# A change to a kernel

A Trainium2 kernel in raw Bass. Each change is traced through the code before it is run; then its result is given, and at the end why.

## The inputs

From the reference program:

~~~python
D_MODEL = 1024
BATCH = 1
SEQ = 512
DEPTH = 2
N_A_LAYERS = DEPTH // 2
N_B_LAYERS = DEPTH - N_A_LAYERS
M_EXPAND = 2
M_D_INNER = M_EXPAND * D_MODEL
M_HEADDIM = 64
M_HEADS = M_D_INNER // M_HEADDIM
M_GROUPS = 4
M_D_STATE = 128
M_D_CONV = 4
M_CHUNK = 128
M_CONV_DIM = M_D_INNER + 2 * M_GROUPS * M_D_STATE
M_IN_DIM = 2 * M_D_INNER + 2 * M_GROUPS * M_D_STATE + M_HEADS
SB_HEAD_DIM = 64
SB_HEADS = D_MODEL // SB_HEAD_DIM
SB_WIDTH = SB_HEADS * SB_HEAD_DIM
SB_BLOCK = 128
EPS = 1e-6
DEPTH_2 = 1
CHUNK = 64
PLE_DIM = 256
A_HEADS = 4
A_DK = 128
A_DV = 128
A_WIDTH = A_HEADS * A_DV
B_HEADS = 8
B_HD = 64
B_WIDTH = B_HEADS * B_HD
B_LEFT_CHUNKS = 8
B_BAND = (B_LEFT_CHUNKS + 1) * CHUNK
MAX_REL = 128
N_REL = 2 * MAX_REL + 1
D_FF = ((8 * D_MODEL // 3 + 255) // 256) * 256
IN_SIZES = (A_HEADS * A_DK, A_HEADS * A_DK, A_WIDTH, A_WIDTH,
            B_WIDTH, B_WIDTH, B_WIDTH,
            D_MODEL, D_MODEL)
D_IN = sum(IN_SIZES)
_drawn_inputs = setup_inputs
def setup_inputs(seed=0):
    out = dict(first_inputs(seed))
    for name, value in second_inputs(seed + 1).items():
        if name != "x":
            out[name + "_2"] = value
    return out
def setup_inputs(seed=0):
    import zlib
    import numpy as np
    out = dict(_drawn_inputs(seed))
    spreads = {}
    factors = {'ada_b': 4.221,
     'm_conv_b': 8.0,
     'm_d': 2.723,
     'm_norm_g': 3.727,
     'kv_ada_b': 8.0,
     'kv_norm_g': 7.299,
     'norm_mix_g_2': 7.525,
     'hgrn_onorm_g_2': 8.0,
     'attn_qnorm_g_2': 8.0,
     'attn_knorm_g_2': 8.0,
     'attn_rel_bias_2': 6.792,
     'norm_ffn_g_2': 7.11,
     'norm_ple_g_2': 64.0,
     'p_2': 3.873,
     'w_ple_gate_2': 5.779,
     'w_ple_proj_2': 3.864}
    for name, (base, spread) in spreads.items():
        noise = np.random.default_rng([zlib.crc32(name.encode()), seed]).standard_normal(out[name].shape)
        drawn = base * np.exp(spread * noise) if base else spread * noise
        out[name] = __import__('jax').numpy.asarray(drawn.astype(out[name].dtype))
    for name, factor in factors.items():
        out[name] = (out[name] * factor).astype(out[name].dtype)
    return out
~~~

## The kernel

This version passes the check below. Parts that the changes do not touch are left out, as marked.

~~~python
from contextlib import ExitStack
import numpy as np
import concourse.bass as bass
from concourse import mybir
F32 = mybir.dt.float32
F32R = mybir.dt.float32r
U8 = mybir.dt.uint8
ALU = mybir.AluOpType
ACT = mybir.ActivationFunctionType
AX = mybir.AxisListType.X
S = 512
D = 1024
EPS = 1e-6
NB = D // 128
def _cols(name, c0, n, k0=0, kb=8):
    return (name, k0, kb, ((c0, n),))
def weight_plan():
    plan = [(("m_in_w", 0, 8, ((5120, 32), (0, 96))), [("dt", 0)])]
    for g in range(4):
        plan.append((("m_in_w", 0, 8, ((4096 + 128 * g, 128), (4608 + 128 * g, 128))),
                     [("cv", 6 * g), ("cv", 6 * g + 1)]))
        for i in range(2):
            plan.append((_cols("m_in_w", 2048 + 512 * g + 256 * i, 256),
                         [("cv", 6 * g + 2 + 2 * i), ("cv", 6 * g + 3 + 2 * i)]))
        for i in range(2):
            plan.append((_cols("m_in_w", 512 * g + 256 * i, 256), [("z", 4 * g + 2 * i), ("z", 4 * g + 2 * i + 1)]))
# ... lines 27 to 32 stand in the diff
        plan.append((_cols("kv_w", 1024 + 256 * i, 256), [("v", 2 * i), ("v", 2 * i + 1)]))
    for i in range(4):
        plan.append((_cols("sb_in_w", 256 * i, 256), [("q", 2 * i), ("q", 2 * i + 1)]))
    for i in range(4):
        plan.append((_cols("sb_in_w", 1024 + 256 * i, 256), [("sz", 2 * i), ("sz", 2 * i + 1)]))
    for i in range(4):
        plan.append((_cols("sb_out_w", 256 * i, 256), [("so", 2 * i), ("so", 2 * i + 1)]))
    for i, kind in enumerate(("hq", "hq", "hf", "hf", "hi", "hi", "hg", "hg", "qb", "qb", "kb", "kb", "vb", "vb")):
# ... lines 41 to 49 left out
    for i in range(4):
        plan.append((_cols("w_out_2", 256 * i, 256), [("wo", 2 * i), ("wo", 2 * i + 1)]))
    for i in range(11):
        plan.append((_cols("w_ffn_gate_2", 256 * i, 256), [("fg", 2 * i), ("fg", 2 * i + 1)]))
        plan.append((_cols("w_ffn_up_2", 256 * i, 256), [("fu", 2 * i), ("fu", 2 * i + 1)]))
    for i in range(4):
# ... lines 56 to 62 stand in the diff
def chunk_words(spec):
    return spec[2] * sum(n for _, n in spec[3])
VEC = [("c", 8), ("ada_b", 48), ("norm_g", 16), ("conv_w", 96), ("conv_b", 24), ("m_d", 16),
       ("m_norm_g", 16), ("kv_ada_b", 16), ("kv_norm_g", 8), ("final_g", 8), ("mix_g", 8),
       ("lb", 4), ("onorm", 1), ("qn", 1), ("kn", 1), ("ffn_g", 8), ("ple_g", 8), ("dtb", 1), ("alog", 1)]
# ... lines 68 to 74 left out
VOFF, VLEN = offsets(VEC)
# ... lines 76 to 79 left out
    def wait_ge(self, sem, value):
        if value > 0 and self.made.get(id(sem), 0) < value:
            self.made[id(sem)] = value
            self.e.wait_ge(sem, value)
class Own:
    def __init__(self, sem):
        self.sem, self.n = sem, 0
# ... lines 87 to 92 left out
def run(gen):
    for _ in gen:
        pass
# ... lines 96 to 116 left out
def take(gen, n):
    for _ in range(n):
        next(gen)
        yield
def idle(n):
# ... lines 122 to 130 stand in the diff
        for k in ks:
            q = lo[k % 2]
# ... lines 133 to 136 left out
HH_AT, HL_AT = h_table()
SQ_AT = {"x": 0, "y0": 8, "y1": 12, "y2": 16, "y3": 20, "out": 24, "so": 32, "wo": 48, "fd": 56}
SA_AT = {"x": 0, "y0": 6, "y1": 8, "y2": 10, "y3": 12, "out": 14, "so": 20, "wo": 32, "fd": 38}
SUM_AT = {"x": 1, "y0": 2, "y1": 3, "y2": 4, "y3": 5, "out": 6, "so2": 7, "so": 8, "wo": 9, "fd": 10}
OFF_PAIRS = [(0, 1), (2, 3), (0, 2), (1, 2), (0, 3), (1, 3)]
def program(nc, wstream, astream, tstream, crow, vec, con, masks, xT, pT, rbx, out, scratch, pscr):
    ctx = ExitStack()
    sbt = lambda n, shape, dt=F32, c=ctx: c.enter_context(nc.sbuf_tensor(n, shape, dt))
    sem = lambda n: ctx.enter_context(nc.semaphore(n))
    raw = sbt("raw", [128, 2, 2048])
    whi = sbt("whi", [128, 2, 2048], F32R)
    wlo = sbt("wlo", [128, 2, 2048], F32R)
    X = sbt("X", [128, NB, S])
    HH = sbt("HH", [128, NB, S], F32R)
    HL = sbt("HL", [128, NB, S], F32R)
    cv = sbt("cv", [128, VLEN])
    cc = sbt("cc", [128, CLEN])
    ada = sbt("ada", [128, 64])
    G1 = sbt("G1", [128, 32])
    cact = sbt("cact", [128, 8])
    SR = sbt("SR", [128, 2, S])
    SQ, R = SR[:, 0, :], SR[:, 1, :]
    TT3 = sbt("tmp", [128, 3, S])
    T = [TT3[:, i, :] for i in range(3)]
# ... lines 161 to 165 left out
    dense = [ctx.enter_context(nc.psum_tensor(f"bank{i}", [128, S], F32)) for i in range(3)]
    zz, tt = (ctx.enter_context(nc.psum_tensor(n, [128, 2, S], F32)) for n in ("zz", "tt"))
    aux = [zz[:, 0, :], zz[:, 1, :], tt[:, 0, :], tt[:, 1, :], ctx.enter_context(nc.psum_tensor("bank7", [128, S], F32))]
# ... lines 169 to 175 left out
    Y = sbt("Y", [128, 16, S], F32, ph)
# ... lines 177 to 196 left out
    ph.close()
    ph = ExitStack()
    KT = sbt("KT", [128, NB, S], F32, ph)
# ... lines 200 to 205 stand in the diff
    below = sbt("below", [128, 16, S], F32, ph)
    SH = sbt("SH", [128, NB, S], F32R, ph)
    SL = sbt("SL", [128, NB, S], F32R, ph)
    ph.close()
    phc.close()
    ph = ExitStack()
    WH = sbt("WH", [128, 8, S], F32R, ph)
# ... lines 213 to 223 left out
    GG = sbt("GG", [128, 4, S], F32, ph2)
# ... lines 225 to 234 left out
    ph3 = ExitStack()
# ... lines 236 to 239 left out
    ph3 = ExitStack()
# ... lines 241 to 244 left out
    WL = sbt("WL", [128, 8, S], F32R, ph)
# ... lines 246 to 249 left out
    pstage = [sbt(f"pst{i}", [128, S], F32, ph) for i in range(3)]
# ... lines 251 to 254 left out
    vcol = lambda name: cv[:, VOFF[name][0]:VOFF[name][0] + VOFF[name][1]]
# ... lines 256 to 262 left out
    l_vec, l_con, l_x = sem("l_vec"), sem("l_con"), sem("l_x")
# ... lines 264 to 267 left out
    l_pw, l_out = [sem(f"l_pw{i}") for i in range(3)], sem("l_out")
    s_hi, s_lo, s_blk, s_part, s_hh = sem("s_hi"), sem("s_lo"), sem("s_blk"), sem("s_part"), sem("s_hh")
    s_hl = {"V": sem("s_hlv"), "G": sem("s_hlg")}
    s_res = sem("s_res")
    s_sq, s_sqa, s_sum, s_rr, s_gain, s_xn = (sem(n) for n in ("s_sq", "s_sqa", "s_sum", "s_rr", "s_gain", "s_xn"))
    s_sc, s_sg, s_c, s_aw, s_am, s_ada, s_mv, s_cp, s_ct, s_cc, l_cr = (
        sem(n) for n in ("s_sc", "s_sg", "s_c", "s_aw", "s_am", "s_ada", "s_mv", "s_cp", "s_ct", "s_cc", "l_cr"))
    s_dtx, s_dte, s_dt, s_acm, s_tk, s_u0 = (
        sem(n) for n in ("s_dtx", "s_dte", "s_dt", "s_acm", "s_tk", "s_u0"))
    s_u, s_q, s_th, s_fin = (sem(n) for n in ("s_u", "s_q", "s_th", "s_fin"))
    s_tx, s_btp, s_cbp, s_ts, s_to, s_yd = (sem(n) for n in ("s_tx", "s_btp", "s_cbp", "s_ts", "s_to", "s_yd"))
    s_xd, s_cb, s_xw, s_m, s_tyo, s_st, s_dsk, s_y, s_yn = (
        sem(n) for n in ("s_xd", "s_cb", "s_xw", "s_m", "s_tyo", "s_st", "s_dsk", "s_y", "s_yn"))
    s_sel, s_we, s_wex, s_ee, s_bt, s_ea = (sem(n) for n in ("s_sel", "s_we", "s_wex", "s_ee", "s_bt", "s_ea"))
# ... lines 282 to 288 stand in the diff
        sem(n) for n in ("s_lbe", "s_lb", "s_hq", "s_hs", "s_hk", "s_hgl", "s_ad", "s_grow", "s_hi1", "s_hgt", "s_hg"))
    s_off, s_ho, s_hoc, s_osq, s_osum, s_or, s_on, s_oah, s_oal = (
        sem(n) for n in ("s_off", "s_ho", "s_hoc", "s_osq", "s_osum", "s_or", "s_on", "s_oah", "s_oal"))
# ... lines 292 to 294 left out
        sem(n) for n in ("s_bq", "s_bs", "s_bm", "s_be", "s_bp", "s_btr", "s_bt2", "s_bv", "s_bo", "s_obh", "s_obl"))
    s_fgt, s_fg, s_fu, s_fh, s_fl, s_wbm, s_ppm, s_pp, s_pg, s_px = (
        sem(n) for n in ("s_fgt", "s_fg", "s_fu", "s_fh", "s_fl", "s_wbm", "s_ppm", "s_pp", "s_pg", "s_px"))
    own_v, own_a = Own(sem("s_own_v")), Own(sem("s_own_a"))
    plan = weight_plan()
    starts = list(np.cumsum([0] + [128 * chunk_words(spec) for spec, _ in plan]))
    ring, at, done_at, chunk_of = [], {}, [], {}
# ... lines 302 to 318 left out
    blk_done = lambda kind, idx: at[kind, idx] + 1
    bank_of = lambda kind, idx: dense[at[kind, idx] % 3]
    res_at = {("out", i): i + 1 for i in range(32)}
    res_at |= {("so", i): 33 + i for i in range(8)} | {("wo", i): 41 + i for i in range(8)} | {("fd", i): 49 + i for i in range(8)}
    def bank_read(kind, idx):
        if kind in ("out", "so", "wo", "fd"):
            return s_res, res_at[kind, idx]
        if kind == "z":
# ... lines 327 to 333 stand in the diff
            return aslot[:, :], l_slot[0], 16 * (h + 2)
        n = (h - 24) % 8
# ... lines 336 to 342 left out
    def conv_dst(hb):
# ... lines 344 to 350 left out
        return Y[:, 4 * g + i - 6, :]
    rows_of = lambda a: 3 - a % 4
    width = lambda a: 128 * (rows_of(a) + 1)
    att = lambda a, hi: W[:, 2 * (a % 4):2 * (a % 4) + 2, 0:hi]
    keeps = flat(W[:, 8:14, :])[:, 0:4 * (S + 1)].rearrange("p (a s) -> p a s", a=4)
# ... lines 356 to 363 stand in the diff
    s_fl2 = {"V": s_fl, "G": sem("s_flg")}
    pp_at = lambda n: 16 * (5 if n else 29)
# ... lines 366 to 371 left out
    def _(e):
        w = Once(e)
        def chunk(i):
# ... lines 375 to 378 left out
            w.wait_ge(s_hi, i - 1)
            w.wait_ge(s_lo, i - 1)
            e.dma_start(raw[:, i % 2, 0:n], src).then_inc(l_raw[i % 2], 16)
        def behind(kind, idx):
            chunk(chunk_of[kind, idx] + 2)
# ... lines 384 to 419 left out
        first = in_proj(0)
        run(take(first, 16))
        weave((first, 60), (ada_blocks(0, 4, 1, 24), 16))
# ... lines 423 to 434 stand in the diff
                yield from idle(16 if i4 else 9)
            for i4 in range(4):
# ... lines 437 to 439 left out
        for kind in ("q", "sz", "so"):
# ... lines 441 to 444 left out
        for kind in ("hq", "hf", "hi", "hg", "qb", "kb", "vb"):
# ... lines 446 to 475 left out
        for i4 in range(4):
            behind("wo", 2 * i4)
# ... lines 478 to 495 stand in the diff
                w.wait_ge(s_blk, blk_done("fd", 7))
                w.wait_ge(l_pw[0], 48)
                w.wait_ge(l_pw[1], 48)
                w.wait_ge(l_pw[2], 32)
                e.dma_start(PP[:, n, :], pscr[n]).then_inc(l_slot[n], 16)
            for n in (2 * i4, 2 * i4 + 1):
                w.wait_ge(s_px, n + 1)
                e.dma_start(out[128 * n:128 * n + 128, :], X[:, n, :]).then_inc(l_out, 16)
        w.wait_ge(l_out, 128)
    @blk.tensor
    def _(e):
        w = Once(e)
        def h_ready(stage):
            def ready(k):
                w.wait_ge(s_hh, HH_AT[stage, k])
                q, n = HL_AT[stage, k]
                w.wait_ge(s_hl[q], n)
            return ready
# ... lines 514 to 518 left out
        def blocks(i, names, js, ncols, ready, hi, lo, kb0=0, first=True, last=True):
            kb = plan[i][0][2]
            wh = whi[:, i % 2, 0:kb * ncols].rearrange("p (k n) -> p k n", k=kb)
            wl = wlo[:, i % 2, 0:kb * ncols].rearrange("p (k n) -> p k n", k=kb)
            w.wait_ge(s_hi, i + 1)
            w.wait_ge(s_lo, i + 1)
# ... lines 525 to 527 left out
            for k in range(kb):
                ready(kb0 + k)
                for b, j in zip(names, js):
                    o, c = bank_of(*b)[:, :], slice(128 * j, 128 * j + 128)
                    e.matmul(o, wh[:, k, c], hi[:, kb0 + k, :], start=first and k == 0, stop=False)
                    e.matmul(o, wh[:, k, c], lo[:, kb0 + k, :], start=False, stop=False)
# ... lines 534 to 539 stand in the diff
                x.then_inc(s_part, 1)
        def block(kind, idx, stage, j=None, ncols=256):
            yield from blocks(chunk_of[kind, idx], [(kind, idx)], (idx % 2 if j is None else j,), ncols,
                              h_ready(stage), *streams(stage))
        def both(kind, idx, stage):
            yield from blocks(chunk_of[kind, idx], [(kind, idx), (kind, idx + 1)], (0, 1), 256, h_ready(stage), *streams(stage))
        def tok_half(kind, idx, half, stage):
            i = chunk_of[kind, idx]
            tb = 2 * (idx % 2) + half
            wh, wl = (t[:, i % 2, :].rearrange("p (k n) -> p k n", k=8) for t in (whi, wlo))
            o, ts = bank_of(kind, idx)[:, 256 * half:256 * half + 256], slice(128 * tb, 128 * tb + 128)
            w.wait_ge(s_hi, i + 1)
            w.wait_ge(s_lo, i + 1)
            if half == 0:
                bank_free(kind, idx)
            for k in range(8):
                h_ready(stage)(k)
                e.matmul(o, HH[:, k, ts], wh[:, k, :], start=(k == 0), stop=False)
# ... lines 558 to 564 stand in the diff
            w.wait_ge(l_con, 16)
            w.wait_ge(s_sqa, sqa or SA_AT[name] + {"y": 2}.get(name[0], 6))
            e.matmul(bank[:, :], ones, acc[:, :], start=True, stop=False)
            w.wait_ge(s_sq, sq or SQ_AT[name] + {"y": 4}.get(name[0], 8))
            e.matmul(bank[:, :], ones, q, start=False, stop=True).then_inc(s_sum, 1)
# ... lines 570 to 645 left out
        first, chunks = in_proj(0), ssd()
# ... lines 647 to 655 left out
        x.then_inc(s_blk, 1)
# ... lines 657 to 664 left out
        def out_proj(g):
            yield
            for n in range(8):
                yield from blocks(chunk_of["out", 8 * g + n], [("out", 8 * g + n)], (n % 4,), 512,
                                  h_ready(f"out{g}"), HH, HL, 4 * (g % 2))
                yield
# ... lines 671 to 677 stand in the diff
                    yield from both(kind, 0, stage)
                    yield
# ... lines 680 to 743 left out
        first = both("hq", 0, "in2")
# ... lines 745 to 885 left out
        first = both("fg", 0, "ffn")
# ... lines 887 to 896 left out
        def f_ready(k):
            w.wait_ge(s_fh, k + 1)
            w.wait_ge(s_fl2["VG"[k % 2]], k // 2 + 1)
        for i4 in range(4):
            for c in range(3):
# ... lines 902 to 923 stand in the diff
        w = Once(e)
        def own(ins):
            ins.then_inc(own_v.sem, 1)
            w.wait_ge(own_v.sem, own_v.up())
        def gain(dst, g, scale, count):
            e.scalar_tensor_tensor(dst, scale, 1.0, g, ALU.add, ALU.mult).then_inc(s_gain, 1)
            w.wait_ge(s_gain, count)
        def normed(stage, k, gains, t=0):
            if k > 2:
                w.wait_ge(s_hh, HH_AT[stage, k - 3])
                q, n = HL_AT[stage, k - 3]
                w.wait_ge(s_hl[q], n)
            e.scalar_tensor_tensor(T[k % 3][:, :], X[:, k, :], gains[:, k:k + 1], R[:, :], ALU.mult, ALU.mult).then_inc(s_xn, 1)
        def low_shifted(stage, k, shift):
            w.wait_ge(s_hh, HH_AT[stage, k])
            e.scalar_tensor_tensor(HL[:, k, :], T[k % 3][:, :], shift[:, k:k + 1], HH[:, k, :].bitcast(F32),
                                   ALU.add, ALU.subtract).then_inc(s_hl["V"], 1)
        def low(stage, k, src):
            w.wait_ge(s_hh, HH_AT[stage, k])
            hi, lo = streams(stage)
            e.tensor_tensor(lo[:, k, :], src, hi[:, k, :].bitcast(F32), ALU.subtract).then_inc(s_hl["V"], 1)
        def low_gained(stage, k, src, gain):
            w.wait_ge(s_hh, HH_AT[stage, k])
            hi, lo = streams(stage)
            e.scalar_tensor_tensor(lo[:, k, :], src, gain, hi[:, k, :].bitcast(F32), ALU.mult, ALU.subtract).then_inc(s_hl["V"], 1)
# ... lines 949 to 965 left out
        def rest(i):
            if i == len(plan):
                return
            n = chunk_words(plan[i][0])
            w.wait_ge(l_raw[i % 2], 16 * (i // 2 + 1))
            w.wait_ge(s_hi, i + 1)
            if i > 1:
                used, v = done_at[i - 2]
                w.wait_ge(used, v)
            e.tensor_tensor(wlo[:, i % 2, 0:n], raw[:, i % 2, 0:n], whi[:, i % 2, 0:n].bitcast(F32),
                            ALU.subtract).then_inc(s_lo, 1)
        def behind(kind, idx):
            rest(chunk_of[kind, idx] + 1)
# ... lines 979 to 1069 left out
        def ssd():
            for u in range(-1, 19):
# ... lines 1072 to 1101 left out
                if 0 <= u < 16:
# ... lines 1103 to 1110 left out
                    elif c < 3:
# ... lines 1112 to 1114 left out
                        e.tensor_tensor(ST[:, :, :], ST[:, :, :], heads(aux[4][:, :]), ALU.add).then_inc(s_st, 1)
                if g > 0 and c == 0:
                    w.wait_ge(s_fin, 10 * g)
                    for q in range(4):
                        n = 4 * (g - 1) + q
                        e.scalar_tensor_tensor(Y[:, n, :], XS[(g - 1) % 2][:, q, :], 0.5, Y[:, n, :],
                                               ALU.mult, ALU.mult).then_inc(s_y, 1)
                yield
                if u < 15:
# ... lines 1124 to 1127 left out
                    if cv_ < 3:
                        w.wait_ge(s_wex, 1)
                        w.wait_ge(s_xd, u + 2)
                        w.wait_ge(s_ts, 3 * gv + cv_)
# ... lines 1132 to 1138 stand in the diff
                    for n in range(4 * g - 4, 4 * g):
                        e.scalar_tensor_tensor(Y[:, n, :], Y[:, n, :], cv[:, o + n:o + n + 1], R,
                                               ALU.mult, ALU.mult).then_inc(s_yn, 1)
                yield
        first, chunks = in_proj(0), ssd()
        run(take(first, 16))
        bank = bank_of("tk", 0)
        w.wait_ge(s_blk, blk_done("tk", 0))
# ... lines 1147 to 1153 left out
        e.scalar_tensor_tensor(cbc[:, :], flat(E[1][:, :, :]), 1.0, cbc[:, :], ALU.add, ALU.mult).then_inc(s_cc, 1)
# ... lines 1155 to 1159 left out
        def residual(kind, idx, k, gate=None):
            i = res_at[kind, idx]
            w.wait_ge(s_blk, blk_done(kind, idx))
            w.wait_ge(s_res, i - 8)
            if gate is None:
# ... lines 1165 to 1170 stand in the diff
            x.then_inc(s_res, 1)
        def out_proj(g):
# ... lines 1173 to 1175 left out
            for n in range(8):
                if n % 4 == 2:
# ... lines 1178 to 1183 stand in the diff
        def norm_shifted(stage, gains, shift):
            for k in range(8):
                normed(stage, k, gains)
# ... lines 1187 to 1192 stand in the diff
        w.wait_ge(s_res, 32)
        norm_shifted("kv", G1[:, 8:16], ada[:, 24:32])
# ... lines 1195 to 1505 left out
        fg = vcol("ffn_g")
# ... lines 1507 to 1519 left out
            e.tensor_tensor(FL[:, n, :], T[n % 3][:, :], FH[:, n, :].bitcast(F32), ALU.subtract).then_inc(s_fl2["V"], 1)
        behind("fg", 0)
        w.wait_ge(s_rr, SUM_AT["wo"])
        for i11 in range(11):
            for n in (2 * i11, 2 * i11 + 1):
                w.wait_ge(s_blk, blk_done("fg", n))
                w.wait_ge(s_fg, n - 2)
                e.tensor_tensor(pstage[n % 3][:, :], bank_of("fg", n)[:, :], R, ALU.mult).then_inc(s_fgr, 1)
                if n % 2 == 0 and n > 0:
                    behind("fg", n)
            for n in (2 * i11, 2 * i11 + 1):
                q = T[n % 3][:, :]
                w.wait_ge(s_fgt, n + 1)
                w.wait_ge(s_fgr, n + 1)
                e.scalar_tensor_tensor(q, q, 1.0, pstage[n % 3][:, :], ALU.add, ALU.mult).then_inc(s_fg, 1)
            for n in (2 * i11, 2 * i11 + 1):
                q = T[n % 3][:, :]
                w.wait_ge(s_blk, blk_done("fu", n))
                w.wait_ge(s_fg, n + 1)
                e.scalar_tensor_tensor(q, q, 0.5, bank_of("fu", n)[:, :], ALU.mult, ALU.mult).then_inc(s_fu, 1)
# ... lines 1540 to 1575 stand in the diff
        def own(ins):
            ins.then_inc(own_a.sem, 1)
            w.wait_ge(own_a.sem, own_a.up())
        def high(i):
            if i == len(plan):
# ... lines 1581 to 1586 left out
            e.activation(whi[:, i % 2, 0:n], raw[:, i % 2, 0:n], ACT.Copy).then_inc(s_hi, 1)
        def behind(kind, idx):
            high(chunk_of[kind, idx] + 1)
        def rsqrt(bank, count, dst):
            w.wait_ge(s_c, 1)
            own(e.activation(dst, bank, ACT.Ln, scale=1.0 / count, bias=eps_ap))
            return e.activation(dst, dst, ACT.Exp, scale=-0.5)
# ... lines 1594 to 1599 left out
        def square(src, dst, scale=1.0):
# ... lines 1601 to 1611 left out
        def high_of(src, k):
            e.activation(HH[:, k, :], src, ACT.Copy).then_inc(s_hh, 1)
# ... lines 1614 to 1644 left out
        own(e.activation(dd, dd, ACT.Exp, scale=-1.0))
# ... lines 1646 to 1655 left out
        def tanh(hb):
            kind, idx = conv_name(hb)
            w.wait_ge(s_fin, t_free[hb, "h"])
            if kind == "cv":
                w.wait_ge(s_q, conv_no(hb) + 1)
# ... lines 1661 to 1666 stand in the diff
                bank = bank_of(kind, idx)[:, :]
# ... lines 1668 to 1673 stand in the diff
                    w.wait_ge(s_q, n - 1)
                    w.wait_ge(s_u0, 1)
                    e.activation(U[n % 2][:, 3:S + 3], bank, ACT.Copy, scale=0.5)
# ... lines 1677 to 1684 left out
        def ssd():
            for u in range(-1, 19):
# ... lines 1687 to 1718 left out
                if g > 0 and c == 0:
                    w.wait_ge(s_sum, SUM_AT[f"y{g - 1}"] - 1)
                    w.wait_ge(s_yn, 4 * g - 4)
                    w.wait_ge(s_y, 4 * g - 2)
                    square(Y[:, 4 * g - 4, :], SQ)
                    square(Y[:, 4 * g - 3, :], R)
                if g > 0 and c == 1:
                    w.wait_ge(s_sqa, SA_AT[f"y{g - 1}"] + 2)
                    w.wait_ge(s_y, 4 * g)
                    square(Y[:, 4 * g - 1, :], R)
                yield
        first, chunks = in_proj(0), ssd()
        w.wait_ge(l_cr, 16)
        e.activation(flat(E[1][:, :, :]), cbc[:, :], ACT.Tanh, scale=0.5).then_inc(s_ct, 1)
# ... lines 1733 to 1735 left out
        e.activation(flat(EL[:, :, :]), bank_of("tk", 0)[:, 256:352], ACT.Exp).then_inc(s_wex, 1)
        load_ac(0)
        run(take(first, 36))
# ... lines 1739 to 1749 stand in the diff
                if n % 4 == 0:
                    behind("out", 8 * g + n)
                yield from idle(3)
                if g == 3:
                    w.wait_ge(s_res, 25 + n)
                    square_x("out", n)
# ... lines 1756 to 1767 stand in the diff
        for n in range(8):
            if n % 2 == 0:
                behind("k", n)
            w.wait_ge(s_blk, blk_done("k", n))
            e.activation(KT[:, n, :], bank_of("k", n)[:, :], ACT.Copy).then_inc(s_kt, 1)
        def token_copy(kind, idx, dst, done):
            i, pr = divmod(idx, 2)
            w.wait_ge(s_blk, blk_done(kind, idx))
            e.activation(dst[:, 2 * pr:2 * pr + 2, 256 * i:256 * i + 256], halves(bank_of(kind, idx)[:, :]),
                         ACT.Copy).then_inc(done, 1)
        for idx in range(8):
            if idx % 2 == 0:
                behind("v", idx)
            if idx < 7:
# ... lines 1782 to 1788 stand in the diff
            if k == 2:
                token_copy("v", 7, VT, s_vt)
            if k == 4:
                behind("q", 0)
        def query(n):
            w.wait_ge(s_blk, blk_done("q", n))
            e.activation(QT[:, n, :], bank_of("q", n)[:, :], ACT.Copy, scale=0.125).then_inc(s_qt, 1)
# ... lines 1796 to 1820 left out
        def attention():
            for r in range(-1, 36):
                for a in live(r):
# ... lines 1824 to 1828 left out
                    e.activation(att(a, hi), zz[:, :, 0:hi], ACT.Sigmoid).then_inc(s_bk, 1)
                yield
                for a in live(r - 2):
                    hi = width(a)
                    w.wait_ge(s_tr, a + 1)
                    e.activation(att(a, hi), tt[:, :, 0:hi], ACT.Copy).then_inc(s_at, 1)
                yield
                for a in live(r - 3):
                    if a % 4 == 3 and a < 31:
                        w.wait_ge(s_av, a + 1)
                        e.activation(QT[:, a // 4, :], aux[4][:, :], ACT.Copy).then_inc(s_o, 1)
                yield
# ... lines 1841 to 1846 stand in the diff
        lnexp()
        w.wait_ge(s_sum, SUM_AT["out"])
        w.wait_ge(s_gain, 7)
        for n in range(8):
            if n % 2 == 0:
                behind("so", n)
            w.wait_ge(s_res, 33 + n)
            m = 2 * n - 2
            if n > 0:
                w.wait_ge(s_sqa, SA_AT["so"] + m - 2)
            square(X[:, n, :], T[m % 3][:, :] if n else R, g2[:, n:n + 1])
            e.activation(HH[:, n, :], X[:, n, :], ACT.Copy, scale=G1[:, 24 + n:25 + n]).then_inc(s_hh, 1)
            if n > 0:
                w.wait_ge(s_sqa, SA_AT["so"] + m - 1)
            square(X[:, n, :], T[(m + 1) % 3][:, :] if n else SQ)
        behind("hq", 0)
        w.wait_ge(s_sum, SUM_AT["so2"])
        own(e.activation(R, aux[1][:, :], ACT.Ln, scale=1.0 / D, bias=eps2_ap))
        e.activation(R, R, ACT.Exp, scale=-0.5).then_inc(s_rr, 1)
# ... lines 1866 to 2018 left out
        fg = vcol("ffn_g")
        lnexp()
        for n in range(8):
            if n % 2 == 0:
                behind("wo", n)
            w.wait_ge(s_res, 41 + n)
            square_x("wo", n)
            e.activation(HH[:, n, :], X[:, n, :], ACT.Copy, scale=fg[:, n:n + 1]).then_inc(s_hh, 1)
        behind("fg", 0)
        w.wait_ge(s_sum, SUM_AT["wo"])
        rsqrt(aux[0][:, :], D, R[:, :]).then_inc(s_rr, 1)
        exptanh()
        for i11 in range(11):
            if i11 > 0:
                behind("fg", 2 * i11)
            for n in (2 * i11, 2 * i11 + 1):
                w.wait_ge(s_fgr, n + 1)
                if n > 2:
                    w.wait_ge(s_fl2["VG"[(n - 3) % 2]], (n - 3) // 2 + 1)
                e.activation(T[n % 3][:, :], pstage[n % 3][:, :], ACT.Tanh, scale=0.5).then_inc(s_fgt, 1)
            behind("fu", 2 * i11)
# ... lines 2040 to 2081 stand in the diff
        def add(sq, n, tile, acc=SQ):
            w.wait_ge(s_sq, sq)
            w.wait_ge(s_sqa, n - 1)
            e.tensor_tensor(acc, acc, tile, ALU.add).then_inc(s_sqa, 1)
# ... lines 2086 to 2088 left out
        def low(stage, k, src):
            w.wait_ge(s_hh, HH_AT[stage, k])
            e.tensor_tensor(HL[:, k, :], src, HH[:, k, :].bitcast(F32), ALU.subtract).then_inc(s_hl["G"], 1)
# ... lines 2092 to 2094 left out
        def ssd():
            for u in range(-1, 19):
                g, c = divmod(u, 4)
                for n in range(4):
                    if g > 0 and c == 1 and n % 2 == 0:
# ... lines 2100 to 2105 stand in the diff
            yield
            for n in range(8):
                yield from idle(3)
# ... lines 2109 to 2143 left out
        for i11 in range(11):
            n = 2 * i11 + 1
            w.wait_ge(s_fh, n + 1)
            e.tensor_tensor(FL[:, n, :], T[n % 3][:, :], FH[:, n, :].bitcast(F32), ALU.subtract).then_inc(s_fl2["G"], 1)
# ... lines 2148 to 2155 stand in the diff
    return v.T
def constants():
    i = np.arange(128)
# ... lines 2159 to 2167 left out
def kernel(**inputs):
# ... lines 2169 to 2183 left out
    first = np.zeros((2, 128), np.float32)
# ... lines 2185 to 2195 left out
    pT = a["p_2"][0, 0].T.reshape(2, 128, 512).transpose(1, 0, 2)
# ... lines 2197 to 2205 left out
    pscr = nc.dram_tensor("pscr", (8, 128, 512), F32, kind="Internal").ap()
# ... lines 2207 to 2209 left out
~~~

## The check

Each version is built for the chip and then run in the instruction-level simulator with its race detector on. The run must end, and the outputs must be finite and agree with the reference within bounds. A version can fail by a data race, a semaphore race, a deadlock, NaN or inf, wrong values, a read of memory that it has not written, or a refusal by the build. The simulator fills memory that was never written with NaN and refuses most reads of bytes that still belong to an earlier tile. The race detector takes semaphore waits and drains, with what follows from them, as order. Queue order serves between TensorE's matmuls and transposes, except in the row-tile case below; on another engine it does not order a compute instruction's write after an earlier compute instruction's read, whatever the distance. It also counts as data races, when nothing orders them, two engines on one PSUM bank and 32-partition quadrant, reads included; two matmuls from different row tiles of one tiling mode into one bank and quadrant; and two Pool instructions in which different Q7 cores both read or both write the same 16 partitions, the cores being counted from each operand's start partition. A wait on an engine's compute instruction covers its earlier compute instructions. Most reads of SBUF or PSUM bytes last written under another tensor's name are refused, padding included.

## Change 1, to the kernel above

~~~diff
--- before.py
+++ after.py
@@ -27,6 +27,7 @@
     for g in range(4):
         for i in range(2):
             plan.append((_cols("m_out_w", 512 * i, 512, 4 * g, 4), [("out", 8 * g + 4 * i + j) for j in range(4)]))
+    plan.append((_cols("w_ple_proj_2", 0, 1024, 0, 2), [("pp", n) for n in range(8)]))
     for i in range(4):
         plan.append((_cols("kv_w", 256 * i, 256), [("k", 2 * i), ("k", 2 * i + 1)]))
     for i in range(4):
@@ -56,7 +57,6 @@
         for k0, kb in ((0, 8), (8, 8), (16, 6)):
             last = k0 == 16
             plan.append((_cols("w_ffn_down_2", 256 * i, 256, k0, kb), [("fd", 2 * i), ("fd", 2 * i + 1)] if last else []))
-    plan.append((_cols("w_ple_proj_2", 0, 1024, 0, 2), [("pp", n) for n in range(8)]))
     for i in range(4):
         plan.append((_cols("w_ple_gate_2", 256 * i, 256), [("pg", 2 * i), ("pg", 2 * i + 1)]))
     return plan
@@ -122,9 +122,9 @@
     for _ in range(n):
         yield
 H_STAGES = [("in", range(8), "VV"), ("out0", range(4), "GG"), ("out1", range(4, 8), "GG"), ("out2", range(4), "GG"),
-            ("out3", range(4, 8), "GG"), ("kv", range(8), "VV"), ("sb", range(8), "VV"), ("so", range(8), "VV"),
-            ("in2", range(8), "VV"), ("wo", range(8), "VV"), ("ffn", range(8), "VV"), ("p", range(6, 8), "VV"),
-            ("ple", range(8), "VG")]
+            ("out3", range(4, 8), "VV"), ("p", range(2), "VV"), ("kv", range(8), "VV"), ("sb", range(8), "VV"), ("so", range(8), "VV"),
+            ("in2", range(8), "VV"), ("wo", range(8), "VV"), ("ffn", range(8), "VV"),
+            ("ple", range(8), "VV")]
 def h_table():
     hh, hl, n = {}, {}, {"V": 0, "G": 0}
     for stage, ks, lo in H_STAGES:
@@ -200,6 +200,11 @@
     VT = sbt("VT", [128, 4, D], F32, ph)
     QT = sbt("QT", [128, NB, S], F32, ph)
     OZ = sbt("OZ", [128, NB, S], F32, ph)
+    ph3 = ExitStack()
+    PR = sbt("PR", [128, 2, S], F32, ph3)
+    PH, PL = (sbt(n, [128, 2, S], F32R, ph3) for n in ("PH", "PL"))
+    PO = [sbt(f"PO{i}", [128, S], F32, ph3) for i in range(3)]
+    ph3.close()
     W = sbt("W", [128, 14, S], F32, ph)
     ph.close()
     ph = ExitStack()
@@ -282,7 +287,7 @@
     s_kt, s_vt, s_qt, s_sz = (sem(n) for n in ("s_kt", "s_vt", "s_qt", "s_sz"))
     s_szt, s_qk, s_tr, s_av = (sem(n) for n in ("s_szt", "s_qk", "s_tr", "s_av"))
     s_bk, s_ls, s_at, s_o, s_go = (sem(n) for n in ("s_bk", "s_ls", "s_at", "s_o", "s_go"))
-    s_vk = sem("s_vk")
+    s_hk2, s_pgr = sem("s_hk2"), sem("s_pgr")
     s_rcm, s_rc = sem("s_rcm"), sem("s_rc")
     s_hfr, s_hgr, s_gar, s_gbr, s_fgr = (sem(n) for n in ("s_hfr", "s_hgr", "s_gar", "s_gbr", "s_fgr"))
     s_lbe, s_lb, s_hq, s_hs, s_hk, s_hgl, s_ad, s_grow, s_hi1, s_hgt, s_hg = (
@@ -327,7 +332,7 @@
             return s_fin, 10 * (idx // 4) + 7 + idx % 4
         of = {"dt": s_dtx, "cv": s_u, "tk": s_wex, "k": s_kt, "v": s_vt, "q": s_qt, "sz": s_sz, "hq": s_hq, "hf": s_hfr,
               "hi": s_hi1, "hg": s_hgr, "qb": s_qb, "kb": s_qb, "vb": s_vb, "ga": s_gar, "wa": s_wa, "gb": s_gbr, "wb": s_wb,
-              "fg": s_fgr, "fu": s_fu, "pg": s_pg}
+              "fg": s_fgr, "fu": s_fu, "pg": s_pgr}
         return of[kind], idx + 1 + (4 if kind == "kb" else 0)
     def ada_slot(h):
         if h < 24:
@@ -356,8 +361,8 @@
     keep = lambda a, c0, c1: keeps[:, 2 * (a % 2):2 * (a % 2) + 2, c0:c1]
     live = lambda *units: [a for a in units if 0 <= a < 32]
     some = lambda a: [a] if 0 <= a < 16 else []
-    streams = lambda stage: {"so": (SH, SL), "wo": (WH, WL)}.get(stage, (HH, HL))
-    xn_at = {s: 8 * n for n, s in enumerate(("in", "kv", "sb", "ple"))}
+    streams = lambda stage: {"so": (SH, SL), "wo": (WH, WL), "p": (PH, PL)}.get(stage, (HH, HL))
+    xn_at = {s: 8 * n for n, s in enumerate(("in", "kv", "sb"))}
     conv_name = lambda hb: ("cv", 6 * (hb // 10) + hb % 10) if hb % 10 < 6 else ("z", 4 * (hb // 10) + hb % 10 - 6)
     l_mk = sem("l_mk")
     s_offp = sem("s_offp")
@@ -423,12 +428,18 @@
         for g in range(1, 4):
             weave((in_proj(g), 80), (ada_blocks(4 * g, 4 * g + 4, 1, 24), 16))
         weave((chain(out_proj(0), out_proj(1)), 66), (ada_blocks(16, 20, 1, 24), 16))
+        w.wait_ge(s_y, 16)
+        e.dma_start(PR[:, :, :], pT).then_inc(l_x, 16)
         weave((chain(out_proj(2), out_proj(3)), 66), (ada_blocks(20, 24, 1, 24), 16))
+        behind("pp", 0)
         w.wait_ge(s_hh, HH_AT["out3", 7])
-        w.wait_ge(s_hl["G"], HL_AT["out3", 7][1])
+        w.wait_ge(s_hl["V"], HL_AT["out3", 7][1])
         w.wait_ge(s_blk, blk_done("out", 31))
         for h in range(24, 32):
             ada_load(h)
+        for n in range(8):
+            w.wait_ge(s_pp, n + 1)
+            e.dma_start(pscr[n], PO[n % 3][:, :]).then_inc(l_pw[n % 3], 16)
         def kv_proj():
             for i4 in range(4):
                 behind("k", 2 * i4)
@@ -478,18 +489,9 @@
         for i11 in range(11):
             behind("fg", 2 * i11)
             behind("fu", 2 * i11)
-        w.wait_ge(s_fh, 21)
-        w.wait_ge(s_fl2["G"], 10)
-        w.wait_ge(s_fl2["V"], 11)
-        for k in range(2):
-            e.dma_start(T[1 + k][:, :], pT[:, k, :]).then_inc(l_x, 16)
         for i4 in range(4):
             for c in range(3):
                 chunk(chunk_of["fd", 2 * i4] + c)
-        behind("pp", 0)
-        for n in range(8):
-            w.wait_ge(s_pp, n + 1)
-            e.dma_start(pscr[n], pstage[n % 3][:, :]).then_inc(l_pw[n % 3], 16)
         for i4 in range(4):
             behind("pg", 2 * i4)
             for n in (2 * i4, 2 * i4 + 1):
@@ -534,6 +536,8 @@
                     x = e.matmul(o, wl[:, k, c], hi[:, kb0 + k, :], start=False, stop=last and k == kb - 1)
                     if last and k == kb - 1:
                         x.then_inc(s_blk, 1)
+                    elif b == ("z", 15) and k < 4:
+                        x.then_inc(s_hk2, 1)
                 if k < kb - 1:
                     yield
             if not last and js[-1] == 1:
@@ -558,7 +562,7 @@
                 e.matmul(o, HL[:, k, ts], wh[:, k, :], start=False, stop=False)
                 x = e.matmul(o, HH[:, k, ts], wl[:, k, :], start=False, stop=(k == 7))
                 if kind == "v" and idx == 7 and half == 1 and k < 7:
-                    x.then_inc(s_vk, 1)
+                    x.then_inc(s_hk2, 1)
             if half == 1:
                 x.then_inc(s_blk, 1)
         def sum_of(name, bank, q, acc=SQ, sqa=None, sq=None):
@@ -671,7 +675,24 @@
         weave((chain(out_proj(0), out_proj(1)), 66), (chunks, 28))
         run(chain(out_proj(2), out_proj(3)))
         w.wait_ge(s_xd, 16)
-        sum_of("out", aux[0], T[0][:, :])
+        w.wait_ge(s_rr, SUM_AT["y3"])
+        w.wait_ge(s_y, 16)
+        w.wait_ge(s_st, 12)
+        i = chunk_of["pp", 0]
+        wh, wl = (t[:, i % 2, :].rearrange("p (k n) -> p k n", k=2) for t in (whi, wlo))
+        for n in range(8):
+            if n == 2:
+                sum_of("out", aux[0], T[0][:, :])
+            o, c = aux[1 + n % 4][:, :], slice(128 * n, 128 * n + 128)
+            w.wait_ge(s_hi, i + 1)
+            w.wait_ge(s_lo, i + 1)
+            w.wait_ge(s_pp, n - 3)
+            for k in range(2):
+                h_ready("p")(k)
+                e.matmul(o, wh[:, k, c], PH[:, k, :], start=(k == 0), stop=False)
+                e.matmul(o, wh[:, k, c], PL[:, k, :], start=False, stop=False)
+                x = e.matmul(o, wl[:, k, c], PH[:, k, :], start=False, stop=(k == 1))
+            x.then_inc(s_ppm, 1)
         def feature(kind, n, stage):
             for i in range(0, n, 2):
                 if i == 0:
@@ -902,22 +923,11 @@
                 for j in range(2):
                     run(blocks(chunk_of["fd", 2 * i4] - 2 + c, [("fd", 2 * i4 + j)], (j,), 256, f_ready, FH, FL,
                                8 * c, c == 0, c == 2))
-        i = chunk_of["pp", 0]
-        wh, wl = (t[:, i % 2, :].rearrange("p (k n) -> p k n", k=2) for t in (whi, wlo))
-        for n in range(8):
-            if n == 1:
-                sum_of("fd", aux[0], T[0][:, :])
-            o, c = aux[1 + n % 4][:, :], slice(128 * n, 128 * n + 128)
-            w.wait_ge(s_hi, i + 1)
-            w.wait_ge(s_lo, i + 1)
-            w.wait_ge(s_pp, n - 3)
-            for k in range(2):
-                h_ready("p")(6 + k)
-                e.matmul(o, wh[:, k, c], HH[:, 6 + k, :], start=(k == 0), stop=False)
-                e.matmul(o, wh[:, k, c], HL[:, 6 + k, :], start=False, stop=False)
-                x = e.matmul(o, wl[:, k, c], HH[:, 6 + k, :], start=False, stop=(k == 1))
-            x.then_inc(s_ppm, 1)
-        for n in range(8):
+        first = both("pg", 0, "ple")
+        run(take(first, 3))
+        sum_of("fd", aux[0], T[0][:, :])
+        run(first)
+        for n in range(2, 8):
             run(block("pg", n, "ple"))
     @blk.vector
     def _(e):
@@ -1132,7 +1142,7 @@
                         e.tensor_tensor(XW[:, :, :], xd[:, :, :], WE[:, cv_, hs].unsqueeze(2).to_broadcast([128, 8, 64]),
                                         ALU.mult).then_inc(s_xw, 1)
                 yield
-                if g > 0 and c == 2:
+                if 0 < g < 4 and c == 2:
                     w.wait_ge(s_rr, SUM_AT[f"y{g - 1}"])
                     w.wait_ge(s_y, 4 * g)
                     o = VOFF["m_norm_g"][0]
@@ -1165,6 +1175,11 @@
                 if kind == "fd":
                     own(e.tensor_tensor(bank_of(kind, idx)[:, :], bank_of(kind, idx)[:, :], R, ALU.mult))
                 x = e.tensor_tensor(X[:, k, :], bank_of(kind, idx)[:, :], X[:, k, :], ALU.add)
+            elif kind == "out" and idx > 23:
+                w.wait_ge(s_rr, SUM_AT["y3"])
+                own(e.tensor_tensor(Y[:, idx % 8, :], bank_of(kind, idx)[:, :], R, ALU.mult))
+                x = e.scalar_tensor_tensor(X[:, k, :], Y[:, idx % 8, :], ada[:, gate + k:gate + k + 1], X[:, k, :],
+                                           ALU.mult, ALU.add)
             else:
                 x = e.scalar_tensor_tensor(X[:, k, :], bank_of(kind, idx)[:, :], ada[:, gate + k:gate + k + 1], X[:, k, :],
                                            ALU.mult, ALU.add)
@@ -1178,6 +1193,14 @@
                     behind("out", 8 * g + n)
                 yield from idle(3)
                 residual("out", 8 * g + n, n, 16)
+                if g == 2 and n == 3:
+                    o = VOFF["m_norm_g"][0] + 12
+                    for q in range(4):
+                        low_gained("out3", 4 + q, Y[:, 12 + q, :], cv[:, o + q:o + q + 1])
+                if g == 3 and n == 0:
+                    w.wait_ge(l_x, 32)
+                    for k in range(2):
+                        low("p", k, PR[:, k, :])
                 yield
         weave((chain(out_proj(0), out_proj(1)), 66), (chunks, 28), (ada_blocks(16, 20), 16))
         weave((chain(out_proj(2), out_proj(3)), 66), (ada_blocks(20, 24), 16))
@@ -1187,6 +1210,7 @@
                 if k > 0:
                     low_shifted(stage, k - 1, shift)
             low_shifted(stage, 7, shift)
+        behind("pp", 0)
         ada_bias(8, 24, "kv_ada_b", 0, 10)
         gain(G1[:, 8:16], vcol("kv_norm_g"), ada[:, 32:40], 5)
         w.wait_ge(s_rr, SUM_AT["out"])
@@ -1540,36 +1564,35 @@
                 if n % 2 == 0:
                     behind("fu", n)
             f_low(2 * i11)
-        rest(chunk_of["fd", 0] - 1)
-        for k in (6, 7):
-            w.wait_ge(l_x, 48)
-            low("p", k, T[k - 5][:, :])
+        pg = vcol("ple_g")
         for n in range(8):
-            if n % 2 == 0 and n > 0:
+            if n % 2 == 0:
                 rest(chunk_of["fd", n] - 1)
-            if n % 2 == 0:
                 rest(chunk_of["fd", n])
             residual("fd", n, n)
             if n % 2 == 0:
                 behind("fd", n)
-        behind("pp", 0)
-        w.wait_ge(s_rr, SUM_AT["fd"])
+            if n > 0:
+                w.wait_ge(s_res, 48 + n)
+                low_gained("ple", n - 1, X[:, n - 1, :], pg[:, n - 1:n])
         w.wait_ge(s_res, 56)
-        for k in range(8):
-            if k == 6:
-                w.wait_ge(s_ppm, 8)
-            normed("ple", k, vcol("ple_g"))
-            if k % 2 == 0 and k > 0:
-                low("ple", k - 2, T[(k - 2) % 3][:, :])
-        low("ple", 6, T[0][:, :])
-        for n in range(8):
+        low_gained("ple", 7, X[:, 7, :], pg[:, 7:8])
+        def last_out(n):
             q = T[n % 3][:, :]
-            if n % 2 == 0:
-                behind("pg", n)
             w.wait_ge(s_pg, n + 1)
             w.wait_ge(l_slot[n], pp_at(n))
             own(e.tensor_tensor(q, q, PP[:, n, :], ALU.mult))
             e.tensor_tensor(X[:, n, :], X[:, n, :], q, ALU.add).then_inc(s_px, 1)
+        behind("pg", 0)
+        w.wait_ge(s_rr, SUM_AT["fd"])
+        for n in range(8):
+            if n % 2 == 0 and n > 0:
+                behind("pg", n)
+            w.wait_ge(s_blk, blk_done("pg", n))
+            e.tensor_tensor(T[n % 3][:, :], bank_of("pg", n)[:, :], R, ALU.mult).then_inc(s_pgr, 1)
+            if n > 0:
+                last_out(n - 1)
+        last_out(7)
     @blk.scalar
     def _(e):
         w = Once(e)
@@ -1661,6 +1684,21 @@
                 e.activation(t_of[hb, "h"][:, :], t_of[hb, "q"][:, :], ACT.Tanh).then_inc(s_th, 1)
             else:
                 e.activation(t_of[hb, "h"][:, :], bank_of(kind, idx)[:, :], ACT.Tanh, scale=0.5).then_inc(s_th, 1)
+        def out_split(g):
+            for q in range(4):
+                if g == 3:
+                    w.wait_ge(s_y, 16)
+                else:
+                    w.wait_ge(s_yn, 4 * g + q + 1)
+                if g == 0:
+                    w.wait_ge(s_hk2, q + 1)
+                else:
+                    w.wait_ge(s_blk, blk_done(*(("z", 15) if g == 1 else ("out", 8 * g - 9))))
+                if g == 3:
+                    o = VOFF["m_norm_g"][0] + 12 + q
+                    e.activation(HH[:, 4 + q, :], Y[:, 12 + q, :], ACT.Copy, scale=cv[:, o:o + 1]).then_inc(s_hh, 1)
+                else:
+                    high_of(Y[:, 4 * g + q, :], 4 * (g % 2) + q)
         def in_proj(g):
             for hb in range(10 * g, 10 * g + 10):
                 kind, idx = conv_name(hb)
@@ -1668,6 +1706,8 @@
                 if hb % 2 == 0:
                     behind(kind, idx)
                 yield from idle(7)
+                if hb == 39:
+                    out_split(0)
                 w.wait_ge(s_blk, blk_done(kind, idx))
                 if kind == "cv":
                     n, c = conv_no(hb), conv_blk(hb)
@@ -1739,11 +1779,6 @@
         weave((first, 24), (take(chunks, 4), 4))
         for g in range(1, 4):
             weave((in_proj(g), 80), (take(chunks, 16), 16))
-        def out_split(g):
-            for q in range(4):
-                w.wait_ge(s_yn, 4 * g + q + 1)
-                w.wait_ge(s_blk, blk_done(*(("z", 15) if g < 2 else ("out", 8 * g - 9))))
-                high_of(Y[:, 4 * g + q, :], 4 * (g % 2) + q)
         def out_proj(g):
             yield
             for n in range(8):
@@ -1756,12 +1791,22 @@
                 yield
                 if n == 3 and g < 3:
                     out_split(g + 1)
-        out_split(0)
+                if n == 5 and g == 2:
+                    w.wait_ge(l_x, 32)
+                    for k in range(2):
+                        e.activation(PH[:, k, :], PR[:, k, :], ACT.Copy).then_inc(s_hh, 1)
         weave((chain(out_proj(0), out_proj(1)), 66), (chunks, 28))
         run(chain(out_proj(2), out_proj(3)))
+        behind("pp", 0)
         lnexp()
-        w.wait_ge(s_sum, SUM_AT["out"])
-        rsqrt(aux[0][:, :], D, R[:, :]).then_inc(s_rr, 1)
+        for n in range(8):
+            if n == 2:
+                w.wait_ge(s_sum, SUM_AT["out"])
+                w.wait_ge(s_res, 32)
+                rsqrt(aux[0][:, :], D, R[:, :]).then_inc(s_rr, 1)
+            w.wait_ge(s_ppm, n + 1)
+            w.wait_ge(l_pw[n % 3], 16 * (n // 3))
+            e.activation(PO[n % 3][:, :], aux[1 + n % 4][:, :], ACT.Copy).then_inc(s_pp, 1)
         for k in range(8):
             high_shifted("kv", k, ada[:, 24:32])
         sigmoids()
@@ -1782,7 +1827,7 @@
                 token_copy("v", idx, VT, s_vt)
         for k in range(8):
             if k < 7:
-                w.wait_ge(s_vk, k + 1)
+                w.wait_ge(s_hk2, 4 + k + 1)
             else:
                 w.wait_ge(s_blk, blk_done("v", 7))
             high_shifted("sb", k, ada[:, 40:48])
@@ -1841,6 +1886,8 @@
         proj = sb_proj()
         next(proj)
         next(proj)
+        for n in range(3):
+            w.wait_ge(l_pw[n], (48, 48, 32)[n])
         weave((attention(), 111), (proj, 120))
         so_high(6)
         so_high(7)
@@ -2040,42 +2087,24 @@
             for n in (2 * i11, 2 * i11 + 1):
                 w.wait_ge(s_fu, n + 1)
                 e.activation(FH[:, n, :], T[n % 3][:, :], ACT.Copy).then_inc(s_fh, 1)
+        pg = vcol("ple_g")
         high(chunk_of["fd", 0] - 1)
         lnexp()
-        for k in range(2):
-            w.wait_ge(l_x, 48)
-            w.wait_ge(s_blk, blk_done("fu", 21))
-            high_of(T[1 + k][:, :], 6 + k)
-        w.wait_ge(s_fl2["G"], 11)
-        w.wait_ge(s_hl["V"], HL_AT["p", 7][1])
         for i4 in range(4):
             for c in range(0 if i4 else 1, 3):
                 high(chunk_of["fd", 2 * i4] - 1 + c)
             for n in (2 * i4, 2 * i4 + 1):
                 w.wait_ge(s_res, 49 + n)
                 square_x("fd", n)
-        behind("pp", 0)
-        def high_ple(k):
-            w.wait_ge(s_xn, xn_at["ple"] + k + 1)
-            w.wait_ge(s_ppm, 8 if k > 5 else 0)
-            high_of(T[k % 3][:, :], k)
+                e.activation(HH[:, n, :], X[:, n, :], ACT.Copy, scale=pg[:, n:n + 1]).then_inc(s_hh, 1)
+        behind("pg", 0)
+        w.wait_ge(s_sum, SUM_AT["fd"])
+        rsqrt(aux[0][:, :], D, R[:, :]).then_inc(s_rr, 1)
         for n in range(8):
-            if n == 1:
-                w.wait_ge(s_sum, SUM_AT["fd"])
-                rsqrt(aux[0][:, :], D, R[:, :]).then_inc(s_rr, 1)
-            w.wait_ge(s_ppm, n + 1)
-            w.wait_ge(l_pw[n % 3], 16 * (n // 3))
-            e.activation(pstage[n % 3][:, :], aux[1 + n % 4][:, :], ACT.Copy).then_inc(s_pp, 1)
-            if n > 1:
-                high_ple(n - 2)
-        high_ple(6)
-        high_ple(7)
-        for n in range(8):
-            if n % 2 == 0:
+            if n % 2 == 0 and n > 0:
                 behind("pg", n)
-            w.wait_ge(s_blk, blk_done("pg", n))
-            w.wait_ge(s_px, n - 2)
-            e.activation(T[n % 3][:, :], bank_of("pg", n)[:, :], ACT.Sigmoid).then_inc(s_pg, 1)
+            w.wait_ge(s_pgr, n + 1)
+            e.activation(T[n % 3][:, :], T[n % 3][:, :], ACT.Sigmoid).then_inc(s_pg, 1)
     @blk.gpsimd
     def _(e):
         w = Once(e)
@@ -2100,6 +2129,8 @@
                         add(SQ_AT[f"y{g - 1}"] + 2 + n // 2, SA_AT[f"y{g - 1}"] + 1 + n // 2, R)
                     yield
         def out_split(g):
+            if g == 3:
+                return
             for q in range(4):
                 low(f"out{g}", 4 * (g % 2) + q, Y[:, 4 * g + q, :])
         def out_proj(g):
@@ -2148,8 +2179,6 @@
         for i4 in range(4):
             add_x("fd", 2 * i4)
             add_x("fd", 2 * i4 + 1)
-        for k in range(1, 8, 2):
-            low("ple", k, T[k % 3][:, :])
     ctx.close()
 def columns(v):
     v = v.reshape(-1, 128)
~~~

### Trace

1. Hunks in order.
   - Plan: `pp` chunk moves to just after the `out` chunks.
   - `H_STAGES`: `out3` "VV"; `p` is range(2), before `kv`; `ple` "VV".
   - SBUF: `PR`, `PH`, `PL`, `PO` overlay `W`.
   - Semaphores: `s_vk` becomes `s_hk2`; `s_pgr` is new and is the bank reader for `pg`.
   - `streams` gains `p`; `xn_at` loses `ple`.
   - Sync: one `pT` DMA into `PR`, earlier; `PO` stores to `pscr` before kv; the late copies go.
   - TensorE: `s_hk2` on z15, pp matmuls after out3, `both("pg", 0)` interleaved with the fd sum.
   - VectorE: no y3 gain pass, R applied in residuals 24..31 through `Y`, new lows, new ple/pg tail.
   - ScalarE: `out_split(0)` at hb 39, `out_split(3)` from raw Y, `PH`, `PO`, new tail.
   - Pool: out3 and ple lows removed.

2. Counts. ScalarE increments `s_hh` for out2, then out3 (g 2, n 3), then p (g 2, n 5), then kv, which is the table's order. VectorE raises `s_hl["V"]` by four for out3 (g 2, n 3), two for p (g 3, n 0), then kv. Pool keeps out0 to out2. Every reader takes its count from the table, so these agree.

3. Does `s_hk2` mix meanings? z15 gives k=0..3, so 1..4; the last half of v7 gives k=0..6, so 5..11. ScalarE waits q+1 for out0 and `4 + k + 1` for sb. The increment sits on the last of three matmuls at k, after the wh·hi and wh·lo ones. The Trainium skill (TensorE page) states that matmuls complete in program order, so earlier blocks' reads of HH[q] are covered. Pool's HL[q] follows `s_hh`. Closed.

4. Can `out_split(0)` at hb 39 hang? Its next line already waited for the whole z15 block; the split needs only its first four k steps, plus `s_yn` 4 from VectorE's u=6. It asks nothing of TensorE beyond what that line asked.

5. y3 without its gain pass. `s_yn` now ends at 12; printed users ask at most 12 (`4*g-4` at g=4, out_split(2) at q=3). out_split(3) waits `s_y` 16. ScalarE writes g·Y into HH[4+q] after blk out15, out1's last reader of those rows. VectorE writes g·Y−HH into HL. R is per token, so multiplying the out3 product by R gives the same value. VectorE reads Y after `s_hh`, whose producer waited for `s_y` 16, so its own RAW on Y closes as well.

6. Residual idx 24..31 writes `Y[:, idx % 8, :]`, rows 0..7. Old readers are the splits of out0 and out1 (ScalarE, Pool); TensorE waited for their `s_hh` and `s_hl` before those blocks, and VectorE waits on `s_blk`. Then `own` precedes the read. R must survive to residual 31: ScalarE now waits `s_res` 32 before its rsqrt into R. Closed. Sync's `ada_load(24..31)` waits blk out31 and not `s_res` 32; its slot lines are left out, so overlap with Y[6] or Y[7] cannot be shown.

7. `PR` load. `l_x` goes from 16 to 32 with one DMA of [128,2,512], matching pT's shape; both readers wait 32. KT, VT, QT and OZ are 16 KiB each, so PR begins at 64 KiB of the phase, PO spans 76 to 82 KiB, and W spans 64 to 92 KiB. Sync waits `s_y` 16 first, the last printed use of XS. Would this stall weights? VectorE reaches u=16 midway through the out0/out1 weave, with those chunks already loaded. It progresses.

8. pp matmuls. Let the last out chunk be c: pp is c+1, k0 is c+2. ScalarE and VectorE split c+1 behind out28; sync loads c+2 behind out28 and c+3 behind pp. n=0..3 use aux[1..4]; n=4 waits `s_pp` 1, n=7 waits `s_pp` 4. At n=2 TensorE emits the out sum. ScalarE has copied n=0,1 and then waits for that sum and `s_res` 32; both arrive without `s_pp` 3. No cycle appears. Aux banks were left by ssd behind `s_st` 12, `s_y` 16, `s_xd` 16 and `s_rr` y3. ScalarE's last reads of them precede `s_kt`, which attention's KT reads rest on.

9. `PO` stores. PO[n%3] is rewritten after `l_pw` reaches 16·(n//3): 16 at n=3, 32 at n=6. Three, three and two stores give 48, 48, 32, the values ScalarE awaits before attention writes W. PR, PH and PL reads ended before `s_ppm` 8. The `keeps` region starts at W[8], exactly PO[2]; its printed use follows the sigmoids. Any separate setup write is in left-out lines. `pscr` readers wait 48/48/32 as well.

10. fd and ple. ScalarE lost `s_fl2["G"]` 11 before square_x writes T. Does T[0] (n=21) race with Pool's read? `s_res` 49 needs blk fd0, and `f_ready(21)` waits G 11 and `f_ready(20)` V 11. That chain closes it. HH for ple is likewise written after blk fd0, behind all ffn reads. VectorE's low for n-1 waits `s_res` 48+n, so its X read follows its write.

11. Weights: sync loads fd+0..+2; i4=3 covers pg0 and pg2, then behind pg0 takes pg4. ScalarE splits up to pg0 at i4=3, c=2; VectorE does so behind fd6. `take(first, 3)` stops after k=2, then the fd sum, then k=3..7. `pg` 0 and 1 need banks freed by fd5 and fd6 residuals, which do not need pg.

12. Final loop. n=0: T[0]=bank·R after `s_rr` fd, so T[0]'s TensorE read is finished. n=3: T[0] is rewritten after last_out(0)'s add; last_out(1)'s `own` at n=2 waits on a later VectorE instruction and covers that add. Middle n=5: last_out(3)'s own at n=4 covers last_out(2). Last n=7: last_out(5)'s own covers last_out(4). ScalarE's in-place sigmoid lies between `s_pgr` and `s_pg`. R for fd is rewritten after `s_res` 56. Operands: VectorE takes one PSUM input here, legal.

13. Weighing: the riskiest new accesses are the PO/PR overlay of W and the Y scratch rows; printed closers are the `l_pw` (48, 48, 32) waits before attention and `s_res` 32 before R changes. The remaining doubt is the left-out slot map and the `keeps` setup. No printed line leads to a fault, so the forecast is a pass.

Verdict before the run: it passes the check (chance of passing: 72 in 100).

### Result

The version passed the check. It also gave the right result on a Trainium2 chip.

## Why change 1 passed

A near version failed with a data race:

~~~text
RaceCondition: Single-core race (core 0)
WRITE(Y) without proper synchronization with prior op READ(Y) which is DVE instruction #439, but this WRITE is only synchronized with DVE instructions through #438.
Prior Instruction I-9711 : DVE TensorScalarPtr wait:S[s_own_v]>=74 out=[dt.float32@X_set:[[4096, 128], [1, 512]]] in=[dt.float32@Y_set:[[8192, 128], [1, 512]], dt.float32@ada_set+16:[[64, 128], [1, 1]], dt.float32@X_set:[[4096, 128], [1, 512]]] op0=AluOpType.mult reverse0=False op1=AluOpType.add reverse1=False apply_transpose=False is_tensor_scalar_addr=False is_scalar_tensor_tensor=True is_tensor_tensor_scan=False negate_second_output=False  update:S[s_res]++1
[cut]
~~~

From that version to this one:

~~~diff
--- before.py
+++ after.py
@@ -1178,6 +1178,6 @@
             elif kind == "out" and idx > 23:
                 w.wait_ge(s_rr, SUM_AT["y3"])
-                own(e.tensor_tensor(Y[:, 0, :], bank_of(kind, idx)[:, :], R, ALU.mult))
-                x = e.scalar_tensor_tensor(X[:, k, :], Y[:, 0, :], ada[:, gate + k:gate + k + 1], X[:, k, :],
+                own(e.tensor_tensor(Y[:, idx % 8, :], bank_of(kind, idx)[:, :], R, ALU.mult))
+                x = e.scalar_tensor_tensor(X[:, k, :], Y[:, idx % 8, :], ada[:, gate + k:gate + k + 1], X[:, k, :],
                                            ALU.mult, ALU.add)
             else:
~~~

The easiest place to break is the Y scratch in `residual` for `idx > 23`. The product bank·R goes into Y, `own` waits for that write, and `scalar_tensor_tensor` then reads the row and raises `s_res`. Nothing in the next residual waits for that read: its `own` comes after its own write, and `w.wait_ge(s_res, i - 8)` reaches eight residuals back. The rule comes from the check's description: outside TensorE, queue order does not order a compute instruction's write after an earlier compute instruction's read.

`Y[:, idx % 8, :]` keeps it right. For idx 24..31 the rows are 0..7, each written once, so no residual overwrites a row that an earlier one reads. Old readers of those rows, the splits for out0 and out1, lie behind the `s_hh` and `s_hl` waits that TensorE passes before those blocks.

The near version used `Y[:, 0, :]` every time. Its message names DVE instruction #439, the scaled add reading Y into X with `S[s_res]++1`, and a Y write synchronized only through #438. #438 is likely the product that `own` waited for, and the write the next residual's product. The near version's behaviour on a chip: not run.

The trace in hindsight. The forecast was right. Step 6 came nearest: it gave rows 0..7 and closed their old readers, but never asked about the previous residual's read, so distinct rows went uncredited.

Step 8 is false in "ScalarE and VectorE split c+1 behind out28": VectorE's call stands under `if n % 4 == 2:`, so it comes at out30, in the same chunk. Step 9 is false in "its printed use follows the sigmoids": `keep` and `keeps` are only defined in print.

Left-out lines carried parts of step 6 (ada slots), step 8 (Sync's out loads), step 9 (setup of `keeps`) and step 10 (`square_x`). The pass settles the doubts about slots and `keeps` for the simulator, and the chip's result was right.

To carry over. When a VectorE step gains a scratch buffer inside a loop, check that the next trip's write is ordered after this trip's last read: a wait on the scratch's own write does not cover the later read, while one row per trip removes the reuse.
